# A change to a kernel

A Trainium2 kernel in Tile for eight cores. Each change is traced through the code before it is run; then its result is given, and at the end why.

## The inputs

From the reference program:

~~~python
D_MODEL = 2048
BATCH = 1
SEQ = 128
DEPTH = 1
DEC_BATCH = 1
DEC_SEQ = 512
PAST_LEN = 256
GRID_W = 64
S5_WIDTH = D_MODEL // 2
S5_GROUP = 16
S5_GROUPS = S5_WIDTH // S5_GROUP
S5_STATE = 64
DT_MIN = 0.001
DT_MAX = 0.1
SC_WIDTH = D_MODEL // 4
SC_K = 3
CF_WIDTH = D_MODEL // 4
CF_K = 31
N_BRANCH = 3
SPLITS = (S5_WIDTH, S5_WIDTH + SC_WIDTH, S5_WIDTH + 2 * SC_WIDTH, S5_WIDTH + 3 * SC_WIDTH,
          S5_WIDTH + 3 * SC_WIDTH + 2 * CF_WIDTH)
IN_COLS = SPLITS[-1] + N_BRANCH * D_MODEL
N_KEYS = 128
N_EXPERTS = N_KEYS * N_KEYS
PEER_HEADS = 8
PEER_TOPK = 16
PEER_QDIM = 256
PEER_CHUNK = 128
ALPHA = (2 * DEPTH) ** 0.25
BETA = (8 * DEPTH) ** -0.25
LN_EPS = 1e-6
kernel_name = "hybrid_s5_conv_peer_diffusion_step"
_first_inputs = setup_float32
_narrow_inputs = setup_float32
~~~

The reference program's inputs, by name, type and shape, before any split over the cores:

~~~text
x_prompt: bfloat16 [1, 128, 2048]
x_sample: bfloat16 [1, 512, 2048]
state_ssm: bfloat16 [1, 1, 2, 64, 64, 2]
c: bfloat16 [1, 2048]
c_ctx: bfloat16 [2048]
w_mod: bfloat16 [1, 2048, 12288]
b_mod: bfloat16 [1, 12288]
w_in: bfloat16 [1, 2048, 9728]
s5_lam_re: bfloat16 [1, 2, 64, 64]
s5_lam_im: bfloat16 [1, 2, 64, 64]
s5_log_dt: bfloat16 [1, 2, 64]
s5_b_re: bfloat16 [1, 2, 64, 64, 16]
s5_b_im: bfloat16 [1, 2, 64, 64, 16]
s5_c_re: bfloat16 [1, 2, 64, 16, 64]
s5_c_im: bfloat16 [1, 2, 64, 16, 64]
s5_d: bfloat16 [1, 1024]
s5_w_glu: bfloat16 [1, 1024, 1024]
sc_conv_w: bfloat16 [1, 3, 512]
sc_conv_b: bfloat16 [1, 512]
cf_conv_w: bfloat16 [1, 31, 512]
cf_conv_b: bfloat16 [1, 512]
cf_ln_g: bfloat16 [1, 512]
cf_ln_b: bfloat16 [1, 512]
w_pa: bfloat16 [1, 1024, 2048]
w_pb: bfloat16 [1, 512, 2048]
w_pc: bfloat16 [1, 512, 2048]
w_o: bfloat16 [1, 2048, 2048]
ln1_g: bfloat16 [1, 2048]
ln1_b: bfloat16 [1, 2048]
peer_w_q: bfloat16 [1, 2048, 2048]
peer_k1: bfloat16 [1, 128, 128]
peer_k2: bfloat16 [1, 128, 128]
peer_u: bfloat16 [1, 16384, 2048]
peer_v: bfloat16 [1, 16384, 2048]
ln2_g: bfloat16 [1, 2048]
ln2_b: bfloat16 [1, 2048]
~~~

## The kernel

This version passes the check below. Parts that the changes do not touch are left out, as marked.

~~~python
from contextlib import ExitStack
import numpy as np
import concourse.bass as bass
from concourse import mybir
BF = mybir.dt.bfloat16
F32 = mybir.dt.float32
U16 = mybir.dt.uint16
ALU = mybir.AluOpType
ACTF = mybir.ActivationFunctionType
AX = mybir.AxisListType
RG = [list(range(8))]
ALL = ("core_a", "core_b", "hbm")
# ... lines 13 to 53 left out
def _build(tc, ins, outs, dbg=None):
    nc = tc.nc
    V, S, G, T, SP = nc.vector, nc.scalar, nc.gpsimd, nc.tensor, nc.sync
    if dbg is None:
        def dbg(name, ap):
            return None
    def exch(out, inp, stream=None, **kw):
        with tc.collective(replica_groups=RG, shared_outs=[out], sems=1, stream=stream) as cc:
            (r,) = cc.sems
            inc = cc.remote_dma_broadcast_einops(out, inp, remote_sem=r, **kw)
            return cc.wait_inc(r, inc, acquire=[out])
    AG = "R p f -> S p R f"
    def rscat(out, inp, pat, stream=None):
        with tc.collective(replica_groups=RG, shared_outs=[out], shared_ins=[inp], sems=1, stream=stream) as cc:
# ... lines 68 to 71 left out
    def lnexp(after):
        with tc.issue_after(after.ins):
            S.preload_act_table_set(LNEXP)
    def after(i, j):
        tc.add_manual_dep(i.ins, j.ins.name, mybir.DependencyInfo(mybir.DependencyClass.Sync, mybir.DependencyReason.DATA), reason="order of loads")
    def rsq(ap):
        S.activation(ap, ap, ACTF.Ln)
        S.activation(ap, ap, ACTF.Exp, scale=-0.5)
    def bci(ap, n):
        return ap.unsqueeze(len(ap.shape)).to_broadcast(list(ap.shape) + [n])
# ... lines 82 to 84 left out
    SEG = ([(0, 0, 40)], [(0, 0, 24), (1, 24, 40)])
    root = ExitStack()
    with root:
        def pool(stk, name, bufs=1, **kw):
            return stk.enter_context(tc.tile_pool(name=name, bufs=bufs, **kw))
        psum = pool(root, "psum", 1, space=bass.MemoryType.PSUM)
        def pst_(tag, bufs, dt):
            return psum.tile([128, 512 if dt == F32 else 1024], dt, tag=tag, bufs=bufs, name=tag)
        def mm(dt=F32):
            return pst_("mm", 4, dt)
        def sm(dt=F32):
            return pst_("sm", 1, dt)
        def tpp(dt=BF):
            return pst_("tp", 1, dt)
# ... lines 99 to 101 left out
        bigp = pool(root, "big")
        resp = pool(root, "res")
        pagp = pool(root, "pages")
        def page():
            return pagp.tile([128, 16, 256], BF, tag="w", bufs=6, name="pg")
# ... lines 107 to 110 left out
        ordered.enter_context(tc.manual_schedule(engines={mybir.EngineType.PE, mybir.EngineType.Activation, mybir.EngineType.DVE, mybir.EngineType.SP, mybir.EngineType.Pool}))
# ... lines 112 to 114 left out
        sp5 = pool(rst, "sp5", side="right")
        def x8(name):
            return sp5.tile([128, 2304], F32, tag="x8", bufs=1, name=name)
        def x4(name):
            return sp5.tile([128, 2048], BF, tag="x4", bufs=2, name=name)
# ... lines 120 to 123 left out
        xin = x4("xin")
        pes = x4("pes")
        pid = SP.partition_id()
        idf = const.tile([128, 128], F32, name="idf")
        V.memset(idf[:], 1.0)
        G.affine_select(idf[:], idf[:], pattern=[[-1, 128]], compare_op=ALU.is_equal, fill=0.0, base=0, channel_multiplier=1)
        S.dma_start(out=xin[0:64, :], in_=ins["x_sample"][0, :, :])
        S.dma_start(out=xin[64:80, :], in_=ins["x_prompt"][0, :, :])
        prow = mixp.tile([112, 128], BF, name="prow")
        prow2 = mixp.tile([64, 128], BF, name="prow2")
        S.dma_start(out=prow[0:16, :], in_=ins["c"][0, :].rearrange("(k p) -> k p", p=128))
        S.dma_start(out=prow[16:32, :], in_=ins["c_ctx"][:].rearrange("(k p) -> k p", p=128))
        S.preload_act_table_set(LNEXP)
        SP.dma_start(out=pes[0:80, :], in_=petab[bass.ds(pid * 80, 80), :])
        wmodv = ins["w_mod"][0, :, :].rearrange("(k p) c -> p k c", p=128)
        def load_wmod(s):
            w = page()
# ... lines 141 to 155 stand in the diff
            SP.dma_start(out=Bn[:, i, :, :].rearrange("q (d g) s -> q d g s", d=2),
                         in_=ins["s5_b_" + n][0, :, :, :, :].rearrange("d (gp g) p s -> (g p) d gp s", g=2))
        for i, n in enumerate(("re", "im")):
            SP.dma_start(out=Cn[:, i, :, :], in_=ins["s5_c_" + n][0, :, :, :, :].rearrange("d g s p -> (g s) d p"))
        cvr = sp5.tile([34, 128], BF, name="cvr")
        V.memset(cvr[:], 0.0)
        G.dma_start(out=cvr[0:31, 0:64], in_=ins["cf_conv_w"][0, :, :])
        G.dma_start(out=cvr[14:17, 64:128], in_=ins["sc_conv_w"][0, :, :])
        G.dma_start(out=cvr[31:32, 0:64], in_=ins["cf_conv_b"][0:1, :])
        G.dma_start(out=cvr[31:32, 64:128], in_=ins["sc_conv_b"][0:1, :])
        G.dma_start(out=prow[108:109, :], in_=ins["s5_d"][0, :].rearrange("(k p) -> k p", p=128))
        G.dma_start(out=cvr[32:33, 0:64], in_=ins["cf_ln_g"][0:1, :])
        G.dma_start(out=cvr[33:34, 0:64], in_=ins["cf_ln_b"][0:1, :])
        for i, n in enumerate(("ln1_g", "ln1_b", "ln2_g", "ln2_b")):
            G.dma_start(out=prow2[16 * i:16 + 16 * i, :], in_=ins[n][0, :].rearrange("(k p) -> k p", p=128))
        winv = ins["w_in"][0, :, :].rearrange("(k p) c -> p k c", p=128)
        def load_win(pieces, dep=None):
            w = page()
            o = 0
            for base, n in pieces:
                ld = SP.dma_start(out=w[:, :, o:o + n], in_=winv[:, :, bass.ds(pid * n + base, n)])
                if dep is not None:
                    after(ld, dep)
                o += n
            return w
# ... lines 181 to 184 left out
        oneb = const.tile([128, 1], BF, name="oneb")
        V.memset(oneb[:], 1.0)
# ... lines 187 to 190 left out
        def small(name, n=8):
            return sp5.tile([128, n], F32, name=name)
# ... lines 193 to 199 left out
        pm = sp5.tile([128, 2], F32, name="pm")
        G.memset(pm[:], 0.0)
        G.memset(pm[0:64, 0:1], 1.0)
        G.memset(pm[64:128, 1:2], 1.0)
        KT = [abp.tile([128, 4, 128], BF, name=f"KT{g}") for g in range(4)]
        for g in range(4):
            G.memset(KT[g][:], 0.0)
        pads = abp.tile([128, 15 + 512 + 15], BF, name="pads")
        padp = abp.tile([128, 15 + 128 + 15], BF, name="padp")
        G.memset(pads[:], 0.0)
        G.memset(padp[:], 0.0)
# ... lines 211 to 229 stand in the diff
        mv = sp5.tile([80, 2], F32, name="mv")
        s5hd = sp5.tile([8, 2, 128], BF, name="s5hd")
        s5tb = sp5.tile([8, 2, 64], BF, name="s5tb")
        V.tensor_copy(s5tb[:], bci(s5t[:], 64))
        V.bn_aggr(mv[:], st[:])
        V.tensor_copy(s5hd[:], s5h[:].rearrange("a (b r) -> a r b", r=2))
        rs0 = sp5.tile([80, 1], F32, name="rs0")
# ... lines 237 to 240 left out
        modown = const.tile([128, 6, 2, 2], F32, name="modown")
        def modmm(s):
            w = wm[s]
            ps = mm()
            for m in range(2):
# ... lines 246 to 261 stand in the diff
        psb = mm()
# ... lines 263 to 268 stand in the diff
        ang = small("ang")
        tt(lrd[:], lr, dtt[:], ALU.mult)
        tt(ang[:], li, dtt[:], ALU.mult)
        modmm(1)
        modmm(0)
        mag = small("mag")
        S.activation(mag[:], lrd[:], ACTF.Exp)
        rho = abp.tile([128, 8], F32, name="rho")
        S.activation(rho[:], lrd[:], ACTF.Exp, scale=8.0)
        modA = resp.tile([128, 8, 2, 4], F32, name="modA")
        exch(modA[:].rearrange("p r s m -> p r (s m)"), modown[:, 0:2, :, :].rearrange("p s m c -> p (s m c)"), repeat=AG)
        tps = []
        for half in range(2):
            tp = utp()
            for kk in range(8):
                k = half * 8 + kk
                T.transpose(tp[:, kk * 80:(kk + 1) * 80], xh[:, k * 128:(k + 1) * 128], idb[0:80, 0:80])
            tps.append(tp)
        xT = [resp.tile([128, 16, 40], F32, name=f"xT{h}") for h in range(2)]
        def xt_part(q):
            tp = mm()
            for kk in range(4):
                k = q * 4 + kk
                T.transpose(tp[:, kk * 80:(kk + 1) * 80], xs[:, k * 128:(k + 1) * 128], idf[0:80, 0:80])
            for h in range(2):
                S.activation(xT[h][:, q * 4:q * 4 + 4, :], tp[:, 0:320].rearrange("q (k f) -> q k f", k=4)[:, :, h * 40:h * 40 + 40], ACTF.Copy, scale=ALPHA)
# ... lines 295 to 301 stand in the diff
        c2 = TWO_PI - c1
        V.scalar_tensor_tensor(ang[:], nr[:], -c1, ang[:], op0=ALU.mult, op1=ALU.add)
        V.scalar_tensor_tensor(ang[:], nr[:], -c2, ang[:], op0=ALU.mult, op1=ALU.add)
        V.tensor_scalar(ang[:], ang[:], 3.1415925, -3.1415925, op0=ALU.min, op1=ALU.max)
        shf = small("shf")
# ... lines 307 to 312 stand in the diff
        tt(t0[:], li, li, ALU.mult)
        tt(den[:], den[:], t0[:], ALU.add)
        V.reciprocal(den[:], den[:])
        ps = sm()
        idsel = idb[:].rearrange("q (gp g s) -> q gp g s", g=2, s=16)
        for i in range(2):
            for d in range(2):
                for g in range(2):
                    T.matmul(ps[64 * g:64 * g + 64, (i * 2 + d) * 64:(i * 2 + d) * 64 + 64], lhsT=Cn[:, i, d, :], rhs=idsel[:, :, g, :], start=True, stop=True)
        Cc = sp5.tile([128, 2, 8, 16], F32, name="Cc")
        nCi = sp5.tile([128, 8, 16], F32, name="nCi")
        Cr, Ci = Cc[:, 0, :, :], Cc[:, 1, :, :]
        S.copy(Cc[:].rearrange("q i d s -> q (i d s)"), ps[:, 0:256])
        S.activation(nCi[:], Ci, ACTF.Copy, scale=-1.0)
# ... lines 327 to 331 left out
        apr = sp5.tile([128, 9, 8], F32, name="apr")
        api = sp5.tile([128, 9, 8], F32, name="api")
# ... lines 334 to 336 left out
        tt(apr[:, 1, :], mag[:], cs[:], ALU.mult)
        ptmp = [sp5.tile([128, 4, 8], F32, name=f"pt{i}") for i in range(2)]
        for n in (1, 2, 4):
            cmul(apr[:, n + 1:2 * n + 1, :], api[:, n + 1:2 * n + 1, :], apr[:, 1:n + 1, :], api[:, 1:n + 1, :],
                 bcm(apr[:, n, :], 1, n), bcm(api[:, n, :], 1, n), ptmp[0][:, 0:n, :], ptmp[1][:, 0:n, :])
# ... lines 342 to 365 stand in the diff
        tt(t1[:], am1[:], li, ALU.mult)
        tt(zr[:], zr[:], t0[:], ALU.add)
        tt(zi[:], zi[:], t1[:], ALU.subtract)
        tt(zr[:], zr[:], den[:], ALU.mult)
        tt(zi[:], zi[:], den[:], ALU.mult)
        bbr = sp5.tile([128, 8, 16], F32, name="bbr")
        bbi = sp5.tile([128, 8, 16], F32, name="bbi")
# ... lines 373 to 378 stand in the diff
        wglu = mixp.tile([128, 8, 128], BF, name="wglu")
        SP.dma_start(out=wglu[:], in_=ins["s5_w_glu"][0, :, :].rearrange("(k p) c -> p k c", p=128))
        def t5(name):
            return abp.tile([128, 2, 8, 80], F32, tag="t5", bufs=5, name=name)
        E80 = t5("E80")
        bgt = x8("bgt")
        big = [bgt[:, i * 1152:(i + 1) * 1152].rearrange("q (k d s) -> q k d s", k=9, d=8) for i in range(2)]
        gtm = [t5(f"gtm{i}")[:].rearrange("q a b c -> q (a b c)")[:, 0:1152].rearrange("q (k d s) -> q k d s", k=9, d=8) for i in range(2)]
        M1 = [x4(f"M1{i}")[:].rearrange("q (k d g s) -> q k d g s", k=8, d=8, g=2) for i in range(2)]
        M2 = [abp.tile([128, 9, 8, 2, 16], BF, name=f"M2{i}") for i in range(2)]
        def expand(dst, src, nk):
            for g in range(2):
                S.activation(dst[:, 0:nk, :, g, :].rearrange("q k d s -> q (k d) s"), src[:, 0:nk, :, :].rearrange("q k d s -> q (k d) s"),
                             ACTF.Copy, scale=pm[:, g:g + 1])
        def apb(x, nk):
            return bci(x[:, 0:nk, :], 16)
        def axb(x, nk):
            return bcm(x[:], 1, nk)
        def m2s(i, k, d):
            return M2[i][:, k, 4 * d:4 * d + 4, :, :].rearrange("q gp g s -> q (gp g s)")
        def m1s(i, k, d):
            return M1[i][:, k, 4 * d:4 * d + 4, :, :].rearrange("q gp g s -> q (gp g s)")
        M1T = abp.tile([128, 2, 2, 8, 128], BF, name="M1T")
        def m1t(i):
            for d in range(2):
                tp = (tpp if d else sm)(BF)
                for k in range(8):
                    T.transpose(tp[:, k * 128:(k + 1) * 128], m1s(i, k, d), idb[:])
                S.copy(M1T[:, i, d, :, :].rearrange("q k c -> q (k c)"), tp[:])
        dg = abp.tile([128, 31, 128], BF, name="dg")
        def dgs(a, b_):
            for t in range(a, b_):
                S.activation(dg[:, t, :], idb[:], ACTF.Copy, scale=cvp[:, t:t + 1])
        dgs(0, 26)
        tt(big[0][:, 0:8], apb(apr, 8), axb(bbr, 8), ALU.mult)
        tt(big[1][:, 0:8], apb(api, 8), axb(bbi, 8), ALU.mult)
        tt(big[0][:, 0:8], big[0][:, 0:8], big[1][:, 0:8], ALU.subtract)
        d0 = abp.tile([128, 8, 80], F32, name="d0")
        tt(gtm[0][:, 0:8], apb(apr, 8), axb(bbi, 8), ALU.mult, G)
        tt(gtm[1][:, 0:8], apb(api, 8), axb(bbr, 8), ALU.mult, G)
        tt(gtm[0][:, 0:8], gtm[0][:, 0:8], gtm[1][:, 0:8], ALU.add, G)
        G.tensor_copy(d0[:], bci(rho[:], 80))
        G.memset(d0[:, :, 0:1], 0.0)
        G.memset(d0[:, :, 64:65], 0.0)
        expand(M1[0], big[0], 8)
        tt(big[0], apb(apr, 9), bcm(Cr, 1, 9), ALU.mult, G)
        tt(big[1], apb(api, 9), bcm(nCi[:], 1, 9), ALU.mult, G)
        tt(big[0], big[0], big[1], ALU.add, G)
# ... lines 427 to 430 left out
        et = [sp5.tile([128, 8, 32], F32, name=f"et{i}") for i in range(2)]
        for n in (1, 2, 4, 8, 16, 32):
            cmul(E80[:, 0, :, n:2 * n], E80[:, 1, :, n:2 * n], E80[:, 0, :, 0:n], E80[:, 1, :, 0:n],
                 bci(E80[:, 0, :, n - 1], n), bci(E80[:, 1, :, n - 1], n), et[0][:, :, 0:n], et[1][:, :, 0:n])
# ... lines 435 to 440 left out
        for i in range(2):
            h0 = (h0r, h0i)[i]
            G.tensor_copy(Hb[:, i, 0:4, 0], h0[:, 0:4])
            G.memset(Hb[:, i, 0:4, 64:65], 0.0)
            G.tensor_copy(Hb[:, i, 4:8, 64], h0[:, 4:8])
            G.memset(Hb[:, i, 4:8, 80:81], 0.0)
        dmat = sp5.tile([128, 128], BF, name="dmat")
        utst = ExitStack()
        def proj(w, c0, n, h, po=0):
            ps = mm()
            for k in range(16):
                T.matmul(ps[po:po + n, 0:320], lhsT=w[:, k, c0:c0 + n], rhs=Hh[h][:, :, k, :], start=k == 0, stop=k == 15)
            return ps
# ... lines 454 to 475 left out
        def gate(h, b, m):
            pg = proj(gw[b], m * 128, 128, h)
            S.activation(gt[:, b * 2 + m, h], pg[:, 0:320], ACTF.Tanh, scale=0.5)
# ... lines 479 to 495 left out
        Rin = t5("Rin")
        rt = t5("rt")
        def dgn(x, i, gp):
            return x[:, i, :, :].rearrange("q (d g) n -> q d g n", d=2)[:, :, gp, :]
        for gp in range(4):
            sp_ = (utp if gp < 2 else mm)(F32)
            for i in range(2):
                for d in range(2):
                    uu = (u, ur)[d]
                    for j in range(8):
                        k = 7 - j if d == 0 else j
                        T.matmul(sp_[:, (i * 2 + d) * 80:(i * 2 + d) * 80 + 80], lhsT=M1T[32 * gp:32 * gp + 32, i, d, k, :],
                                 rhs=uu[32 * gp:32 * gp + 32, j, :], start=j == 0, stop=j == 7, tile_position=(32 * gp, 0))
            def sv(i):
                return sp_[:, i * 160:i * 160 + 160].rearrange("q (d n) -> q d n", d=2)
            V.tensor_tensor(dgn(Rin, 0, gp), sv(0), dgn(E80, 0, gp), op=ALU.mult)
            V.tensor_tensor(dgn(rt, 0, gp), sv(1), dgn(E80, 1, gp), op=ALU.mult)
            V.tensor_tensor(dgn(Rin, 1, gp), sv(1), dgn(E80, 0, gp), op=ALU.mult)
            V.tensor_tensor(dgn(rt, 1, gp), sv(0), dgn(E80, 1, gp), op=ALU.mult)
        dgs(26, 31)
        expand(M2[0], big[0], 9)
# ... lines 517 to 522 left out
        Rs = t5("Rs")
# ... lines 524 to 526 left out
        modmm(2)
        wm[3] = load_wmod(3)
        wo = page()
        SP.dma_start(out=wo[:], in_=ins["w_o"][0, :, :].rearrange("(k p) c -> p k c", p=128))
        wp = page()[:].rearrange("q a b -> q (a b)").rearrange("q (i k c) -> q i k c", i=2, k=8)
        wpz, wpa = wp[:, 0], wp[:, 1]
        SP.dma_start(out=wpz[0:64], in_=ins["w_pc"][0, :, :].rearrange("(k p) c -> p k c", p=64))
        SP.dma_start(out=wpz[64:128], in_=ins["w_pb"][0, :, :].rearrange("(k p) c -> p k c", p=64))
        SP.dma_start(out=wpa, in_=ins["w_pa"][0, :, :].rearrange("(k p) c -> p k c", p=128))
# ... lines 536 to 543 left out
        dbg("Hs", Hs[:])
        def kgroup(grp):
            ps = (sm, tpp)[grp % 2](F32)
            for q in range(4):
# ... lines 548 to 552 left out
                if tau >= 0:
                    lst.append((0, tau))
                if tau <= 0:
                    lst.append((1, -tau))
                mms = [(m1s(i, 0, d), m2s(i, k, d)) for d, k in lst for i in range(2)]
                if tau == 0:
                    mms.append((dmat[:], idb[:]))
                for n, (a, b_) in enumerate(mms):
                    T.matmul(ps[:, q * 128:(q + 1) * 128], lhsT=a, rhs=b_, start=n == 0, stop=n == len(mms) - 1)
            nq = 4 if grp < 3 else 3
            for g in range(4):
                s = slice(32 * g, 32 * g + 32)
                (V.tensor_copy if grp in (1, 2) else S.copy)(KT[grp][s, 0:nq, s], ps[s, 0:nq * 128].rearrange("q (t c) -> q t c", t=nq)[:, :, s])
        def hbs():
            for i in range(2):
                S.copy(Hb[:, i, 0:4, 1:64], Hs[:, i, 0:4, 0:63])
                S.copy(Hb[:, i, 0:4, 65:81], Hs[:, i, 0:4, 64:80])
                S.copy(Hb[:, i, 4:8, 63::-1], Hs[:, i, 4:8, 0:64])
                S.copy(Hb[:, i, 4:8, 79:64:-1], Hs[:, i, 4:8, 64:79])
                V.tensor_copy(stt[:, :, i], Hs[:, i, :, 79])
        stt = resp.tile([128, 8, 2], BF, name="stt")
        pcs, pcp = mm(), mm()
# ... lines 575 to 582 stand in the diff
        zf = zf_[0:64, 0].rearrange("q a b -> q (a b)").rearrange("q (h r f) -> q h r f", h=2, r=8)
# ... lines 584 to 589 stand in the diff
                S.activation(zf[:, h, :, f0:f1], pv[0:64], ACTF.Identity, bias=cvp[0:64, 31:32])
# ... lines 591 to 601 stand in the diff
            return py[jh][p0:p1, a * 80:b * 80]
        for ti in [7] + [x for x in range(15) if x != 7]:
            tau = ti - 7
            for jh in range(2):
                lo = max(4 * jh, tau, 0)
                hi = min(4 * jh + 4, 8 + min(tau, 0))
                if lo >= hi:
                    continue
                T.matmul(yview(0, 128, jh, lo - 4 * jh, hi - 4 * jh), lhsT=KT[ti // 4][:, ti % 4, :], rhs=u[:, lo - tau:hi - tau, :].rearrange("q j n -> q (j n)"),
                         start=first[jh], stop=False, skip_group_check=True)
                first[jh] = False
        for j in range(8):
            for d in range(2):
                for i in range(2):
                    for gp in range(4):
                        k = j + 1 if d == 0 else 8 - j
# ... lines 618 to 631 stand in the diff
        yah = [mixp.tile([128, 320], BF, name=f"yah{h}") for h in range(2)]
        yst = ExitStack()
        yap = pool(yst, "yap", side="right", reuse_waits="tile")
        YA = []
        for h in range(2):
            yv = ya[h][:].rearrange("q (r c j) -> q r c j", r=8, j=8)
            for jh in range(2):
                pv = py[jh][:, 0:320].rearrange("q (j n) -> q n j", j=4)
                sv_ = pv[:, 0:64, :].rearrange("q (r c) j -> q r c j", c=8)
                if h == 0:
                    S.activation(yv[:, :, :, 4 * jh:4 * jh + 4], sv_[:, :, 0:5, :], ACTF.Gelu_apprx_tanh)
                else:
                    S.activation(yv[:, :, 0:3, 4 * jh:4 * jh + 4], sv_[:, :, 5:8, :], ACTF.Gelu_apprx_tanh)
                    S.activation(yv[:, :, 3:5, 4 * jh:4 * jh + 4], pv[:, 64:80, :].rearrange("q (r c) j -> q r c j", c=2), ACTF.Gelu_apprx_tanh)
            YAh = yap.tile([128, 8, 320], BF, name=f"YA{h}")
            exch(YAh[:], ya[h][:], stream=f"s{h}", repeat=AG)
# ... lines 648 to 654 stand in the diff
                pz = mm()
                T.matmul(pz[0:64, 0:320], lhsT=ones1[0:8, 0:64], rhs=zsa[:, (2 * i + h) * 320:(2 * i + h + 1) * 320], start=True, stop=True)
                pzb.append(pz)
        zmv = t5("zmv")[0:64].rearrange("q a b c -> q a (b c)")
        for h in range(2):
            zm, zv = zmv[:, 0, h * 320:h * 320 + 320], zmv[:, 1, h * 320:h * 320 + 320]
            mk = S.activation(zm, pzb[h][0:64, 0:320], ACTF.Copy, scale=1.0 / 512)
            V.tensor_tensor(zv, zm, zm, op=ALU.mult)
            V.scalar_tensor_tensor(zv, pzb[2 + h][0:64, 0:320], 1.0 / 512, zv, op0=ALU.mult, op1=ALU.subtract)
            V.tensor_scalar(zv, zv, 0.0, EPS, op0=ALU.max, op1=ALU.add)
        S.preload_act_table_set(LNEXP)
        rsq(zmv[:, 1])
        S.preload_act_table_set("gelu_apprx_tanh_and_others")
        for h in range(2):
# ... lines 669 to 673 left out
            S.activation(zm, zz, ACTF.Tanh, scale=0.5)
            V.tensor_scalar(zz, zz, 0.5, None, op0=ALU.mult)
            V.scalar_tensor_tensor(zy[h][0:64].rearrange("q r f -> q (r f)"), zm, 1.0, zz, op0=ALU.add, op1=ALU.mult)
        dbg("zy0", zy[0][:])
# ... lines 678 to 680 left out
        def b5(name):
            return cp.tile([128, 8, 320], BF, tag="b5", bufs=6, name=name)
        ZY = []
        for h in range(2):
            Z = b5(f"ZY{h}")
            exch(Z[:], zy[h][:].rearrange("q r f -> q (r f)"), stream="z", repeat=AG)
            ZY.append(Z)
        Y2 = []
        def glu(h):
            pgl = mm()
            for k in range(8):
                T.matmul(pgl[:, 0:320], lhsT=wglu[:, k, :], rhs=YA[h][:, k, :], start=k == 0, stop=k == 7)
            y2t = cp.tile([128, 320], BF, tag="y2t", bufs=2, name="y2t")
            S.activation(y2t[:], pgl[:, 0:320], ACTF.Tanh, scale=0.5)
            y2 = cp.tile([128, 320], BF, tag="y2", bufs=2, name="y2")
            V.scalar_tensor_tensor(y2[:], y2t[:], 1.0, yah[h][:], op0=ALU.add, op1=ALU.mult)
# ... lines 697 to 705 stand in the diff
        V.tensor_copy(par[:, 32:96], psl_[:, 0:64])
        modmm(5)
        modB = resp.tile([128, 8, 3, 4], F32, name="modB")
        mq = resp.tile([128, 3, 2, 16], F32, name="mq")
# ... lines 710 to 717 stand in the diff
            G.tensor_copy(ge[i][:], bci(x, 40))
        me = [[cp.tile([128, 16, 40], BF, name=f"me{h}{i}") for i in range(2)] for h in range(2)]
        def stats(ps, vb, sb):
            for k in range(16):
                T.matmul(ps[:, 0:40], lhsT=onesD[:], rhs=vb[:, k, :], start=k == 0, stop=k == 15)
            for k in range(16):
                T.matmul(ps[:, 40:80], lhsT=onesD[:], rhs=sb[:, k, :], start=k == 0, stop=k == 15)
        def rstd(ps, tm):
            V.tensor_scalar(tm[:, 1, :], ps[:, 0:40], -1.0, None, op0=ALU.mult)
            V.tensor_tensor(tm[:, 0, :], tm[:, 1, :], ps[:, 0:40], op=ALU.mult)
            V.scalar_tensor_tensor(tm[:, 0, :], ps[:, 40:80], EPS, tm[:, 0, :], op0=ALU.add, op1=ALU.add)
            V.tensor_scalar(tm[:, 0, :], tm[:, 0, :], EPS, None, op0=ALU.max)
            rsq(tm[:, 0, :])
        def norm(v, vn, ps, tm, d_):
            rstd(ps, tm)
# ... lines 733 to 735 left out
        def merge(h):
            for m in range(2):
                pb_, pc_ = mm(), mm()
                for k in range(8):
                    T.matmul(pc_[:, 0:320], lhsT=wpz[0:64, k, m * 128:m * 128 + 128], rhs=ZY[h][0:64, k, :], start=k == 0, stop=k == 7)
                    T.matmul(pb_[:, 0:320], lhsT=wpz[64:128, k, m * 128:m * 128 + 128], rhs=ZY[h][64:128, k, :], start=k == 0, stop=k == 7)
                mt = [cp.tile([128, 320], F32, tag=f"mt{i}", bufs=2, name=f"mt{i}") for i in range(2)]
                V.scalar_tensor_tensor(mt[0][:], gt[:, 2 + m, h], 1.0, pb_[:, 0:320], op0=ALU.add, op1=ALU.mult)
                V.scalar_tensor_tensor(mt[1][:], gt[:, 4 + m, h], 1.0, pc_[:, 0:320], op0=ALU.add, op1=ALU.mult)
                V.tensor_tensor(mt[0][:], mt[0][:], mt[1][:], op=ALU.add)
                pa_ = mm()
                for k in range(8):
                    T.matmul(pa_[:, 0:320], lhsT=wpa[:, k, m * 128:m * 128 + 128], rhs=Y2[h][:, k, :], start=k == 0, stop=k == 7)
                V.scalar_tensor_tensor(mt[1][:], gt[:, 0 + m, h], 1.0, pa_[:, 0:320], op0=ALU.add, op1=ALU.mult)
                mg = cp.tile([128, 320], BF, tag="mg", bufs=2, name="mg")
                V.tensor_tensor(mg[:], mt[0][:], mt[1][:], op=ALU.add)
                M = b5(f"MG{h}{m}")
                exch(M[:], mg[:], stream=f"s{m}", repeat=AG)
                MG[h][m] = M
# ... lines 755 to 758 left out
        def out_proj(h):
            ys = cp.tile([128, 8, 2, 40], BF, tag="ys", bufs=2, name="ys")
            for mo in range(2):
                po = mm()
                for n_ in range(16):
                    m, r = n_ // 8, n_ % 8
                    T.matmul(po[:, 0:320], lhsT=wo[:, r * 2 + m, mo * 128:mo * 128 + 128], rhs=MG[h][m][:, r, :], start=n_ == 0, stop=n_ == 15)
                for c, f0, f1 in SEG[h]:
                    S.activation(ys[:, :, mo, f0:f1], po[:, 0:320].rearrange("q (r f) -> q r f", r=8)[:, :, f0:f1], ACTF.Copy, scale=gth[:, mo, c:c + 1])
            yr = cp.tile([128, 8, 2, 40], BF, tag="yr", bufs=2, name="yr")
            exch(yr[:].rearrange("p r m f -> p r (m f)"), ys[:].rearrange("p r m f -> p r (m f)"), stream=f"s{h}", rearrange="R p S f -> S p R f")
            yrs[h] = yr
        lns = [None, None]
        def lnt(h):
            vb = cp.tile([128, 16, 40], BF, tag="vb", bufs=2, name="vb")
            sb = cp.tile([128, 16, 40], BF, tag="sb", bufs=2, name="sb")
            tm = cp.tile([128, 2, 40], F32, tag="tm", bufs=2, name="tm")
            return vb, sb, tm, (sm() if h == 0 else tpp(F32))
        def ln_a(h):
            V.tensor_tensor(xT[h][:], xT[h][:], yrs[h][:].rearrange("q r m f -> q (r m) f"), op=ALU.add)
            vb, sb, tm, ps = lnt(h)
            S.activation(sb[:], xT[h][:], ACTF.Square)
            V.tensor_copy(vb[:], xT[h][:])
            stats(ps, vb, sb)
            S.preload_act_table_set(LNEXP)
            lns[h] = ps, tm
        def ln_b(h):
            ps, tm = lns[h]
            vb, sb, tm2, ps2 = None, None, None, None
            d_ = xT[h]
            rstd(ps, tm)
            vb = cp.tile([128, 16, 40], BF, tag="vb", bufs=2, name="vb")
# ... lines 791 to 794 left out
            dbg(f"x1{h}", vb[:])
            sb = cp.tile([128, 16, 40], BF, tag="sb", bufs=2, name="sb")
            S.activation(sb[:], vb[:], ACTF.Square)
            tm2 = cp.tile([128, 2, 40], F32, tag="tm", bufs=2, name="tm")
            ps2 = sm() if h == 0 else tpp(F32)
            stats(ps2, vb, sb)
            x1[h] = resp.tile([128, 16, 40], F32, name=f"x1{h}")
            G.tensor_scalar(x1[h][:], vb[:], ALPHA, None, op0=ALU.mult)
            lns[h] = ps2, tm2, vb
        def ln_c(h):
            ps, tm, vb = lns[h]
            h2s = resp.tile([128, 16, 40], BF, name=f"h2s{h}")
            norm(vb, h2s, ps, tm, xT[h])
            V.tensor_tensor(h2s[:], h2s[:], me[h][1][:], op=ALU.mult)
            V.tensor_tensor(h2s[:], h2s[:], me[h][0][:], op=ALU.add)
            Hx = bigp.tile([128, 8, 16, 40], BF, tag="big", bufs=2, name=f"H2{h}")
            exch(Hx[:].rearrange("p r k f -> p r (k f)"), h2s[:].rearrange("p k f -> p (k f)"), stream=f"s{h}", repeat=AG)
            dbg(f"H2{h}", Hx[:])
            H2[h] = Hx
            h2ss[h] = h2s
        def ut_tile(ut, j, ev=(0, 1)):
            us = ustp.tile([128, D], BF, tag="us", bufs=2, name="us")
            SP.dma_start(out=us[:], in_=ins["peer_u"][0, j * 128:(j + 1) * 128, :])
            for half in range(2):
                tp = utp()
                for kk in range(8):
                    k = half * 8 + kk
                    T.transpose(tp[:, kk * 128:(kk + 1) * 128], us[:, k * 128:(k + 1) * 128], idb[:])
                (S.copy if ev[half] else V.tensor_copy)(ut[:, half * 8:half * 8 + 8, :], tp[:].rearrange("q (k c) -> q k c", k=8))
        UT = {}
        upg = {}
        def uts(*js, ev=(0, 1)):
            for j in js:
                if j < 6:
                    t = utbp.tile([128, 16, 128], BF, name=f"ut{j}")[:]
                else:
                    if j % 2 == 0:
                        upg[0] = page()
                    t = upg[0][:, :, 128 * (j % 2):128 * (j % 2) + 128]
                UT[j] = t
                ut_tile(t, j, ev)
        merge(0)
        for s in range(3):
            V.tensor_scalar(mq[:, s, :, :].rearrange("q c (r m) -> q r m c", m=2), modB[:, :, s, :].rearrange("q r (m c) -> q r m c", m=2),
                            1.0 if s == 1 else 0.0, None, op0=ALU.add)
        for h in range(2):
# ... lines 841 to 869 stand in the diff
        pst = ExitStack()
        pp = pool(pst, "pp", reuse_waits="tile")
        def t10(name):
            return pp.tile([128, 8, 16, 40], BF, tag="t10", bufs=5, name=name)
        kr = pp.tile([128, 2, 128], BF, name="kr")
        SP.dma_start(out=kr[:, 0, :], in_=ins["peer_k1"][0, :, :])
        SP.dma_start(out=kr[:, 1, :], in_=ins["peer_k2"][0, :, :])
        kT = pp.tile([128, 2, 128], BF, name="kT")
        tp = utp()
        for i in range(2):
            T.transpose(tp[:, i * 128:i * 128 + 128], kr[:, i, :], idb[:])
        V.tensor_copy(kT[:].rearrange("q a b -> q (a b)"), tp[:, 0:256])
        iof = pp.tile([128, 128], F32, name="iof")
        G.iota(iof[:], pattern=[[1, 128]], base=0, channel_multiplier=0, allow_small_or_imprecise_dtypes=True)
        ioT = pp.tile([128, 128, 8], BF, name="ioT")
        S.copy(ioT[:], bci(iof[:], 8))
        io54 = pp.tile([128, 54, 16], BF, name="io54")
        S.copy(io54[:], bci(iof[:, 0:54], 16))
        qT = pp.tile([128, 2, 640], BF, name="qT")
        sc = pp.tile([128, 5, 2, 128], F32, name="sc")
        def scores(i):
            psc = mm()
            for m in range(2):
                T.matmul(psc[:, m * 128:m * 128 + 128], lhsT=qT[:, m, i * 128:i * 128 + 128], rhs=kT[:, m, :], start=True, stop=True)
            S.copy(sc[:, i].rearrange("q a b -> q (a b)"), psc[:, 0:256])
        for h in range(2):
            for m in range(2):
                pq = mm()
                for k in range(16):
                    T.matmul(pq[:, 0:320], lhsT=wq[:, k, m * 128:m * 128 + 128], rhs=H2[h][:, :, k, :], start=k == 0, stop=k == 15)
                S.copy(qT[:, m, h * 320:h * 320 + 320], pq[:, 0:320])
# ... lines 901 to 903 left out
        exch(sA[:], stt[:].rearrange("q a r -> q (a r)"), stream="z", repeat=AG)
        sO = pp.tile([128, 2, 8, 4, 2], BF, name="sO")
        for d in range(2):
            S.copy(sO[:, d], sA[:, :, d * 8:d * 8 + 8].rearrange("q r (gp i) -> q r gp i", i=2))
        for d in range(2):
            SP.dma_start(out=outs[2][0, 0, d, :, :, :].rearrange("(rgp g) p i -> (g p) rgp i", g=2),
                         in_=sO[:, d].rearrange("q r gp i -> q (r gp) i"))
# ... lines 911 to 913 left out
        for i in range(5):
            tws = [pp.tile([128, 128], F32, tag="tw", bufs=2, name="tw") for _ in range(2)]
# ... lines 916 to 930 left out
        def pairs(dst, src):
            o = 0
            for a0, na, nb in rows:
                n = na * nb
                V.tensor_tensor(dst[:, :, o:o + n].rearrange("q i (a b) -> q i a b", a=na),
                                bci(src[:, 0, :, a0:a0 + na], nb), bcm(src[:, 1, :, 0:nb], 2, na), op=ALU.add)
# ... lines 937 to 1127 left out
~~~

## The check

Each version is built for the chip and then run in the instruction-level simulator with its race detector on. The run must end, and the outputs must be finite and agree with the reference within bounds. A version can fail by a data race, a semaphore race, a deadlock, NaN or inf, wrong values, a read of memory that it has not written, or a refusal by the build. The simulator fills memory that was never written with NaN and refuses most reads of bytes that still belong to an earlier tile. Tile gives a tile its slot at its first write; tiles of one tag take their slots in the order in which the code first writes them, while other ready work may be reordered; a deadlock over slots is found when the kernel is built. The race detector takes semaphore waits and drains, with what follows from them, as order. Queue order serves between TensorE's matmuls and transposes, except in the row-tile case below; on another engine it does not order a compute instruction's write after an earlier compute instruction's read, whatever the distance. It also counts as data races, when nothing orders them, two engines on one PSUM bank and 32-partition quadrant, reads included; two matmuls from different row tiles of one tiling mode into one bank and quadrant; and two Pool instructions in which different Q7 cores both read or both write the same 16 partitions, the cores being counted from each operand's start partition. A wait on an engine's compute instruction covers its earlier compute instructions. Most reads of SBUF or PSUM bytes last written under another tensor's name are refused, padding included.

## Change 1, to the kernel above

~~~diff
--- before.py
+++ after.py
@@ -141,15 +141,15 @@
             SP.dma_start(out=w[:], in_=wmodv[:, :, bass.ds(pid * 256 + s * 2048, 256)])
             return w
         wm = {1: load_wmod(1)}
-        SP.dma_start(out=prow[96:108, :], in_=ins["b_mod"][0, :].rearrange("(s c) -> s c", s=6)[:, bass.ds(pid * 256, 256)].rearrange("s (k p) -> s k p", p=128))
         s5l = sp5.tile([16, 128], BF, name="s5l")
         for i, n in enumerate(("s5_lam_re", "s5_lam_im")):
-            SP.dma_start(out=s5l[8 * i:8 * i + 8, :], in_=ins[n][0, :, :, :].rearrange("d (gp g) p -> (d gp) (g p)", g=2))
+            G.dma_start(out=s5l[8 * i:8 * i + 8, :], in_=ins[n][0, :, :, :].rearrange("d (gp g) p -> (d gp) (g p)", g=2))
         s5t = sp5.tile([8, 2], BF, name="s5t")
-        SP.dma_start(out=s5t[:], in_=ins["s5_log_dt"][0, :, :].rearrange("d (gp g) -> (d gp) g", g=2))
+        G.dma_start(out=s5t[:], in_=ins["s5_log_dt"][0, :, :].rearrange("d (gp g) -> (d gp) g", g=2))
         s5h = sp5.tile([8, 256], BF, name="s5h")
-        SP.dma_start(out=s5h[:], in_=ins["state_ssm"][0, 0, :, :, :, :].rearrange("d (gp g) p r -> (d gp) (g p r)", g=2))
+        G.dma_start(out=s5h[:], in_=ins["state_ssm"][0, 0, :, :, :, :].rearrange("d (gp g) p r -> (d gp) (g p r)", g=2))
         wm[0] = load_wmod(0)
+        SP.dma_start(out=prow[96:108, :], in_=ins["b_mod"][0, :].rearrange("(s c) -> s c", s=6)[:, bass.ds(pid * 256, 256)].rearrange("s (k p) -> s k p", p=128))
         Bn = sp5.tile([128, 2, 8, 16], BF, name="Bn")
         Cn = sp5.tile([128, 2, 2, 64], BF, name="Cn")
         for i, n in enumerate(("re", "im")):
@@ -211,19 +211,19 @@
         par = const.tile([128, 112], F32, name="par")
         ps = mm()
         T.matmul(ps[:, 0:32], lhsT=prow[0:32, :], rhs=idb[0:32, 0:32], start=True, stop=True)
+        xsf = x8("xs")
+        xs = xsf[0:80, 0:2048]
+        V.tensor_tensor(xs[:], xin[0:80, :], pes[0:80, :], op=ALU.add)
         V.tensor_copy(par[:, 0:32], ps[:, 0:32])
         cT = const.tile([128, 2, 16], BF, name="cT")
         sct = const.tile([128, 32], F32, name="sct")
         V.tensor_scalar(sct[:], par[:, 0:32], -1.0, 80.0, op0=ALU.mult, op1=ALU.min)
         S.activation(sct[:], sct[:], ACTF.Exp)
-        xsf = x8("xs")
-        xs = xsf[0:80, 0:2048]
-        V.tensor_tensor(xs[:], xin[0:80, :], pes[0:80, :], op=ALU.add)
-        V.tensor_scalar(sct[:], sct[:], 1.0, None, op0=ALU.add)
         st = sp5.tile([80, 4, 6], F32, name="st")
         V.bn_stats(st[:, 0, :], xs[:, 0:512])
+        V.bn_stats(st[:, 1, :], xs[:, 512:1024])
+        V.tensor_scalar(sct[:], sct[:], 1.0, None, op0=ALU.add)
         V.reciprocal(sct[:], sct[:])
-        V.bn_stats(st[:, 1, :], xs[:, 512:1024])
         V.tensor_tensor(cT[:].rearrange("q a b -> q (a b)"), sct[:], par[:, 0:32], op=ALU.mult)
         for i in (2, 3):
             V.bn_stats(st[:, i, :], xs[:, i * 512:(i + 1) * 512])
@@ -246,16 +246,14 @@
                 for k in range(16):
                     T.matmul(ps[:, 2 * m:2 * m + 2], lhsT=w[:, k, m * 128:(m + 1) * 128], rhs=cT[:, :, k], start=k == 0, stop=k == 15)
             V.tensor_tensor(modown[:, s, :, :], ps[:, 0:4].rearrange("q (m c) -> q m c", m=2), bci(bmod[:, 2 * s:2 * s + 2], 2), op=ALU.add)
-        ps = tpp(F32)
+        ps5 = ps = tpp(F32)
         T.matmul(ps[:, 0:16], lhsT=s5l[:], rhs=idb[0:16, 0:16], start=True, stop=True)
         T.matmul(ps[:, 32:40], lhsT=s5tb[:].rearrange("a b c -> a (b c)"), rhs=idb[0:8, 0:8], start=True, stop=True)
         T.matmul(ps[:, 16:24], lhsT=s5hd[:, 0, :], rhs=idb[0:8, 0:8], start=True, stop=True)
         T.matmul(ps[:, 24:32], lhsT=s5hd[:, 1, :], rhs=idb[0:8, 0:8], start=True, stop=True)
         s5c = abp.tile([128, 40], F32, name="s5c")
-        V.tensor_copy(s5c[:], ps[:, 0:40])
         lr, li, h0r, h0i = s5c[:, 0:8], s5c[:, 8:16], s5c[:, 16:24], s5c[:, 24:32]
         dtt = small("dtt")
-        S.activation(dtt[:], s5c[:, 32:40], ACTF.Exp)
         psv = mm()
         T.matmul(psv[:, 0:34], lhsT=cvr[0:34, :], rhs=idb[0:34, 0:34], start=True, stop=True)
         cvp = abp.tile([128, 34], F32, name="cvp")
@@ -263,6 +261,8 @@
         T.matmul(psb[:, 0:13], lhsT=prow[96:109, :], rhs=idb[96:109, 96:109], start=True, stop=True)
         xh = xin[0:80, :]
         V.tensor_scalar(xh, xs, mv[:, 0:1], rs0[:, 0:1], op0=ALU.subtract, op1=ALU.mult)
+        V.tensor_copy(s5c[:], ps5[:, 0:40])
+        S.activation(dtt[:], s5c[:, 32:40], ACTF.Exp)
         V.tensor_copy(par[:, 96:109], psb[:, 0:13])
         V.tensor_copy(cvp[:], psv[:, 0:34])
         lrd = small("lrd")
@@ -295,7 +295,7 @@
         nr = small("nr")
         MAGIC = 12582912.0
         nrm_ = V.tensor_scalar(nr[:], ang[:], 1.0 / TWO_PI, MAGIC, op0=ALU.mult, op1=ALU.add)
-        wu = load_win([(0, 128), (1024, 64)], dep=nrm_)
+        wu = load_win([(0, 128)], dep=nrm_)
         V.tensor_scalar(cvp[0:64, 0:31], cvp[0:64, 0:31], 0.5, None, op0=ALU.mult)
         V.tensor_scalar(nr[:], nr[:], MAGIC, None, op0=ALU.subtract)
         c1 = 6.28125
@@ -307,6 +307,24 @@
         S.activation(shf[:], ang[:], ACTF.Sin, scale=0.5)
         sn = small("sn")
         snm = S.activation(sn[:], ang[:], ACTF.Sin)
+        mp = resp.tile([128, 2, 2, 16], F32, name="mp")
+        for s in range(2):
+            V.tensor_scalar(mp[:, s, :, :].rearrange("q c (r m) -> q r m c", m=2), modA[:, :, s, :].rearrange("q r (m c) -> q r m c", m=2),
+                            float(s), None, op0=ALU.add)
+        hs = sp5.tile([128, 2, 16, 40], BF, name="hs")
+        Hh = []
+        for h in range(2):
+            ops = [(half, c, f0, f1) for half in range(2) for c, f0, f1 in SEG[h]]
+            for half, c, f0, f1 in ops:
+                i_ = tps[half][:, 0:640].rearrange("q (k f) -> q k f", k=8)[:, :, h * 40 + f0:h * 40 + f1]
+                V.tensor_tensor(hs[:, h, half * 8:half * 8 + 8, f0:f1], i_, bci(mp[:, 1, c, half * 8:half * 8 + 8], f1 - f0), op=ALU.mult)
+            for half, c, f0, f1 in ops:
+                o = hs[:, h, half * 8:half * 8 + 8, f0:f1]
+                V.tensor_tensor(o, o, bci(mp[:, 0, c, half * 8:half * 8 + 8], f1 - f0), op=ALU.add)
+            Hx = bigp.tile([128, 8, 16, 40], BF, tag="big", bufs=2, name=f"H{h}")
+            Hmark = exch(Hx[:].rearrange("p r k f -> p r (k f)"), hs[:, h].rearrange("p k f -> p (k f)"), stream=f"s{h}", repeat=AG)
+            dbg(f"H{h}", Hx[:])
+            Hh.append(Hx)
         den = small("den")
         t0 = small("t0")
         tt(den[:], lr, lr, ALU.mult)
@@ -342,24 +360,6 @@
         am1 = small("am1")
         V.tensor_scalar(am1[:], apr[:, 1, :], -1.0, None, op0=ALU.add)
         zr, zi, t1 = small("zr"), small("zi"), small("t1")
-        mp = resp.tile([128, 2, 2, 16], F32, name="mp")
-        for s in range(2):
-            V.tensor_scalar(mp[:, s, :, :].rearrange("q c (r m) -> q r m c", m=2), modA[:, :, s, :].rearrange("q r (m c) -> q r m c", m=2),
-                            float(s), None, op0=ALU.add)
-        hs = sp5.tile([128, 2, 16, 40], BF, name="hs")
-        Hh = []
-        for h in range(2):
-            ops = [(half, c, f0, f1) for half in range(2) for c, f0, f1 in SEG[h]]
-            for half, c, f0, f1 in ops:
-                i_ = tps[half][:, 0:640].rearrange("q (k f) -> q k f", k=8)[:, :, h * 40 + f0:h * 40 + f1]
-                V.tensor_tensor(hs[:, h, half * 8:half * 8 + 8, f0:f1], i_, bci(mp[:, 1, c, half * 8:half * 8 + 8], f1 - f0), op=ALU.mult)
-            for half, c, f0, f1 in ops:
-                o = hs[:, h, half * 8:half * 8 + 8, f0:f1]
-                V.tensor_tensor(o, o, bci(mp[:, 0, c, half * 8:half * 8 + 8], f1 - f0), op=ALU.add)
-            Hx = bigp.tile([128, 8, 16, 40], BF, tag="big", bufs=2, name=f"H{h}")
-            Hmark = exch(Hx[:].rearrange("p r k f -> p r (k f)"), hs[:, h].rearrange("p k f -> p (k f)"), stream=f"s{h}", repeat=AG)
-            dbg(f"H{h}", Hx[:])
-            Hh.append(Hx)
         tt(zr[:], am1[:], lr, ALU.mult)
         tt(t0[:], api[:, 1, :], li, ALU.mult)
         tt(zi[:], api[:, 1, :], lr, ALU.mult)
@@ -373,6 +373,8 @@
         bt0 = sp5.tile([128, 8, 16], F32, name="bt0")
         bt1 = sp5.tile([128, 8, 16], F32, name="bt1")
         bbm = cmul(bbr[:], bbi[:], Bn[:, 0, :, :], Bn[:, 1, :, :], bci(zr[:], 16), bci(zi[:], 16), bt0[:], bt1[:])
+        ld = SP.dma_start(out=wu[:, :, 128:192], in_=winv[:, :, bass.ds(pid * 64 + 1024, 64)])
+        after(ld, bbm)
         wg_ = load_win([(2560, 64), (1536, 64), (3072, 64), (2048, 64)], dep=bbm)
         gw = {b_: load_win([(3584 + 2048 * b_, 256)], dep=bbm) for b_ in (1, 2, 0)}
         wm[2] = load_wmod(2)
@@ -575,8 +577,6 @@
         for t in range(31):
             T.matmul(pcs[:], lhsT=dg[:, t, :], rhs=pads[:, t:t + 512], start=t == 0, stop=t == 30)
             T.matmul(pcp[:, 0:128], lhsT=dg[:, t, :], rhs=padp[:, t:t + 128], start=t == 0, stop=t == 30)
-        modmm(3)
-        wm[4] = load_wmod(4)
         hbs()
         zy = [mixp.tile([128, 8, 40], BF, name=f"zy{h}") for h in range(2)]
         zf_ = t5("zf")
@@ -584,6 +584,9 @@
         zb = abp.tile([64, 2, 2, 320], BF, name="zb")
         kgroup(1)
         kgroup(0)
+        modmm(3)
+        wm[4] = load_wmod(4)
+        gate(0, 1, 0)
         for h in range(2):
             for c, f0, f1 in SEG[h]:
                 pv = pcp[:, 0:128].rearrange("q (r f) -> q r f", r=8) if c else pcs[:].rearrange("q (r f) -> q r f", r=8)[:, :, 40 * h:40 * h + f1]
@@ -591,11 +594,20 @@
                 V.scalar_tensor_tensor(zy[h][64:128, :, f0:f1], pv[64:128], cvp[64:128, 31:32], scb[64:128, h].rearrange("q (r f) -> q r f", r=8)[:, :, f0:f1], op0=ALU.add, op1=ALU.mult)
         kgroup(2)
         kgroup(3)
-        modmm(4)
-        wm[5] = load_wmod(5)
         zff = zf.rearrange("q h r f -> q (h r f)")
         V.tensor_copy(zb[:, 0].rearrange("q h f -> q (h f)"), zff)
         S.activation(zb[:, 1].rearrange("q h f -> q (h f)"), zff, ACTF.Square)
+        zst = t5("zst")[0:1].rearrange("p a b c -> p (a b c)")
+        for i in range(2):
+            for h in range(2):
+                pz = mm()
+                T.matmul(pz[0:1, 0:320], lhsT=oneb[0:64, 0:1], rhs=zb[:, i, h, :], start=True, stop=True)
+                (V.tensor_copy if h else S.copy)(zst[:, (2 * i + h) * 320:(2 * i + h + 1) * 320], pz[0:1, 0:320])
+        zsa = t5("zsa")[0:8].rearrange("p a b c -> p (a b c)")
+        exch(zsa, zst, stream="z", repeat="R p f -> S (R p) f")
+        gate(0, 1, 1)
+        modmm(4)
+        wm[5] = load_wmod(5)
         py = [utp(F32), utp(F32)]
         first = [True, True]
         def yview(p0, p1, jh, a, b):
@@ -618,14 +630,6 @@
                         rhs = Hb[:, i, 4 * d + gp, 0:80] if d == 0 else Hb[:, i, 4 * d + gp, 1:81]
                         T.matmul(yview(32 * gp, 32 * gp + 32, j // 4, j % 4, j % 4 + 1), lhsT=M2[i][:, k, 4 * d + gp, :, :].rearrange("q g s -> q (g s)"),
                                  rhs=rhs, start=False, stop=(d == 1 and i == 1), tile_position=(0, 32 * gp), skip_group_check=True)
-        zst = t5("zst")[0:1].rearrange("p a b c -> p (a b c)")
-        for i in range(2):
-            for h in range(2):
-                pz = mm()
-                T.matmul(pz[0:1, 0:320], lhsT=oneb[0:64, 0:1], rhs=zb[:, i, h, :], start=True, stop=True)
-                (V.tensor_copy if h else S.copy)(zst[:, (2 * i + h) * 320:(2 * i + h + 1) * 320], pz[0:1, 0:320])
-        zsa = t5("zsa")[0:8].rearrange("p a b c -> p (a b c)")
-        exch(zsa, zst, stream="z", repeat="R p f -> S (R p) f")
         rst.close()
         utbp = pool(utst, "utb", side="right", reuse_waits="tile")
         ya = [mixp.tile([128, 320], BF, name=f"ya{h}") for h in range(2)]
@@ -648,7 +652,7 @@
             YA.append(YAh)
             V.tensor_scalar(yah[h][:], ya[h][:], 0.5, None, op0=ALU.mult)
         dbg("ya0", ya[0][:])
-        gate(0, 1, 0)
+        gate(0, 2, 0)
         pzb = []
         for i in range(2):
             for h in range(2):
@@ -697,9 +701,9 @@
             Y = b5(f"Y2{h}")
             exch(Y[:], y2[:], stream=f"s{h}", repeat=AG)
             Y2.append(Y)
-        gate(0, 1, 1)
+        gate(0, 2, 1)
         glu(0)
-        gate(0, 2, 0)
+        gate(0, 0, 0)
         glu(1)
         psl_ = sm()
         T.matmul(psl_[:, 0:64], lhsT=prow2[:], rhs=idb[0:64, 0:64], start=True, stop=True)
@@ -710,8 +714,6 @@
         exch(modB[:].rearrange("p r s m -> p r (s m)"), modown[:, 3:6, :, :].rearrange("p s m c -> p (s m c)"), stream="z", repeat=AG)
         gth = resp.tile([128, 2, 2], F32, name="gth")
         V.tensor_scalar(gth[:], modown[:, 2, :, :], 0.5, None, op0=ALU.mult)
-        gate(0, 2, 1)
-        gate(0, 0, 0)
         gate(0, 0, 1)
         ge = [cp.tile([128, 16, 40], BF, name=f"ge{i}") for i in range(2)]
         for i, x in enumerate((g1, b1)):
@@ -841,29 +843,25 @@
             for i in range(2):
                 for c, f0, f1 in SEG[h]:
                     G.tensor_copy(me[h][i][:, :, f0:f1], bci(mq[:, i, c, :], f1 - f0))
-        gate(1, 1, 0)
-        gate(1, 1, 1)
-        gate(1, 2, 0)
+        for b in (1, 2, 0):
+            for m in range(2):
+                gate(1, b, m)
+        merge(1)
         out_proj(0)
-        gate(1, 2, 1)
-        gate(1, 0, 0)
-        gate(1, 0, 1)
+        uts(0)
         ln_a(0)
-        merge(1)
-        uts(0)
+        out_proj(1)
         ln_b(0)
         uts(1, 2)
+        ln_a(1)
         ln_c(0)
-        out_proj(1)
-        uts(3, 4, 5)
-        ln_a(1)
-        uts(6, 7)
+        uts(3, 4)
         ln_b(1)
-        uts(8, 9)
+        uts(5, 6, 7)
         wq = page()
         SP.dma_start(out=wq[:], in_=ins["peer_w_q"][0, :, :].rearrange("(k p) c -> p k c", p=128))
         ln_c(1)
-        uts(10, 11, 12, 13, 14, 15)
+        uts(8, 9, 10, 11, 12, 13, 14, 15)
         cs_.close()
         mixs.close()
         yst.close()
~~~

### Trace

1. Diff in order.
 - Head: `prow[96:108]` loads after `load_wmod(0)`; the `s5l`, `s5t`, `s5h` loads go from SP to Pool.
 - DVE: `xs` and `bn_stats` 1 move up.
 - `ps5`: the read of the `tp` bank (`s5c`), with `dtt` after it, moves below `xh`.
 - `wu`: its page is filled by two DMAs, the second after `bbm`.
 - `mp`, `hs` and both H exchanges move up to just after `snm`.
 - `modmm(3)`, `modmm(4)` and the `wm[4]`, `wm[5]` loads move down; gates (0,1,0) and (0,1,1) move up; `zst`/`zsa` (tag `t5`, stream `z`) move before `py`.
 - Remaining gates are reassigned.
 - Tail: gates of h=1, `merge(1)`, `out_proj`, `ln_*` and `uts` are reordered.

2. Head loads. `s5l` is written on rows 0:8 and 8:16, `s5t` on 8 rows and `s5h` on 8 rows, all before their readers `s5tb`, `s5hd` and the matmul on `s5l[:]`. Both sides take the same tensors, and the other parameters (`cvr`) already go through Pool with bf16 tiles. Plain copies are legal there. `prow` rows 96:108 (SP) and row 108 (Pool) are disjoint, and `prow[96:109, :]` is read much later by the `psb` matmul. Nothing reads them in between.

3. DVE reordering. `xs` needs `xin` and `pes`, whose DMAs are issued above, and `x8` has one slot first written here. `sct` still goes `tensor_scalar`, `Exp`, `+1.0`, `reciprocal`, product with `par`. All four `bn_stats` rows precede `bn_aggr`. Data order is unchanged.

4. `ps5`. Could another `tp` tile be wanted before the copy, with one buffer? Between `ps5 = ps = tpp(F32)` and `V.tensor_copy(s5c[:], ps5[:, 0:40])` the code takes only `psv` and `psb`, both `mm()`. Name `ps` is not used for the read, so rebinding is harmless. `s5c` is written before `tt(lrd[:], lr, dtt[:], ...)`, and `dtt` by `Exp` after `s5c`. `lr`, `li`, `h0r`, `h0i` are views made early and emit no read. Closed.

5. `wu`. The old piece (1024, 64) put columns `pid*64+1024` at offset 128; the new DMA writes `wu[:, :, 128:192]` from `bass.ds(pid * 64 + 1024, 64)`. Identical bytes, same tile name. `after(ld, bbm)` takes arguments in the order `load_win` uses. SP then waits for `bbm` before `wg_`, which had `dep=bbm` anyway. Does `bbm` depend on something behind this DMA? It needs `Bn` (loaded), `zr`, `zi` and DVE work, none of which needs `wu`. Its readers by `proj` come later, after `proj` is defined. No cycle.

6. H exchange earlier. `mp` reads `modA`, exchanged above after `modmm(1)` and `modmm(0)`. `hs` reads `tps[0]`, `tps[1]`, transposed above from `xh`. Segments: h=0 covers f 0:40; h=1 covers 0:24 and 24:40, for both halves, so every element of `hs` is written before `exch`. DVE now stalls on `modA` before `den`; `modA` needs only earlier instructions on all eight cores, so the stall ends. `t0`, `den`, `zr` are still created before use. Streams `s0` and `s1` carry H first, as they did.

7. PSUM `mm`, four buffers, around the conv. `pcs`, `pcp` hold two. `kgroup(1)` uses `tp`, `kgroup(0)` uses `sm`. `modmm(3)` takes the third, read by DVE; `gate(0, 1, 0)` the fourth, read by ACT's `Tanh`. Their readers stand before the pcs/pcp readers on DVE and ACT, and need only PE work already issued: `wm[3]` was loaded after `modmm(2)`, `gw[1]` earlier, `Hh[0]` by the exchange. Next come the pcs/pcp reads, `kgroup(2)` and `kgroup(3)`, then four `pz` tiles. At that point all four slots have had their readers issued: modmm, gate, pcs and pcp. PE waits; ACT and DVE do not wait for PE's later work. `gate(0, 1, 1)` and `modmm(4)` then reuse slots from `pz` copies. The cross-engine release wait also keeps an old read and a new matmul off one bank together.

8. `gt`. Is it available for the earlier gate? Its definition is in an unprinted line, but it must stand before the old first call, and every line from the conv to that call is printed without one; so it precedes both. Whether its pool is open cannot be read directly, and nothing printed opens a fitting pool in between.

9. `zst`, `zsa`, five `t5` slots. `zb` is written by DVE (copy) and ACT (`Square`) immediately above; `oneb` is set long before. `zst` gets four 320-wide pieces, 1280 in all, the tile's 2·8·80 floats. Which older `t5` tile might still be needed? Printed readers of `Hs` are in `hbs()`, before. `zf` stays live in both versions. The skipped `py` block reads `KT`, `u`, `Hb`, `M2`, which are shown or used as non-`t5` tiles where printed. Order of first writes stays zf, zst, zsa, zmv. Stream `z` stays zsa, ZY, modB, sA.

10. Pages, six slots. With gw 1, 2, 0, `wo` and `wp` live, one slot carries wm3, wm4, wm5 in turn; each load follows the `modmm` that frees its predecessor. SP waits for PE only, and PE does not need the later load. Closed.

11. Gates. h=0: (1,0), (1,1), (2,0), (2,1), (0,0), (0,1), six, all before `merge(0)`. h=1: the loop over b in (1, 2, 0) gives six before `merge(1)`.

12. Tail, tag `b5`, six slots: ZY0, ZY1, Y20, Y21, MG00, MG01 fill them. MG10 and MG11 need two freed, and `merge(0)` ended the reads of ZY0 and Y20. So `merge(1)` before `out_proj(0)` does not need MG0's release. `out_proj(0)` then reads MG00, MG01.

13. Layer-norm tags. `vb` (2): ln_a(0) #1, ln_b(0) #2, ln_a(1) #3 takes #1's slot, whose stats were issued; ln_c(0) reads #2; ln_b(1) #4 follows it. `tm` is first written in `rstd`: ln_b(0), ln_c(0), ln_b(1), ln_c(1), matching creation order. `sb` is consumed by `stats` each time. PSUM: h=0 on `sm`, h=1 on `tpp`, so ln_a(1) before ln_c(0) does not collide. `yrs[1]` is set by `out_proj(1)` before `ln_a(1)`. `H20` takes H0's slot, last read by the h=0 gates.

14. `uts`: 0; 1,2; 3,4; 5,6,7; 8 to 15 is every j once. Page pairs 6/7, 8/9 up to 14/15 give five pages, plus `wq`, six. The gw pages, `wp` and `wo` are finished by then (`out_proj(1)` precedes). SP's `wq` load before `us` of 8 waits on nothing later.

15. Weighing. No fault appears in the printed lines. The riskiest new access is the early `zst`/gate group while pcs and pcp are held; it closes because the reads of modmm(3), gate, pcs and pcp all come before the first `pz` in each engine's order. Residual doubt lies in unprinted `t5` readers and the pool of `gt`. The forecast is a pass.

Verdict before the run: it passes the check (chance of passing: 80 in 100).

### Result

The version passed the check.

## Why change 1 passed

A near version deadlocked:

~~~text
concourse.bass_interp.DeadlockException: Deadlock detected!
Tile us_2193 (needed by I-2194, InstDMACopy from kernel.py::819) is waiting for a slot of tag 'us' (without tag= or offset=, a tile's tag is its name) of pool 'ust' (bufs=2); all of that tag's slots are held by us_2014, us_2170.
Tile mm_1494 (needed by I-1495, InstMatmult from kernel.py::454) is waiting for a slot of tag 'mm' (without tag= or offset=, a tile's tag is its name) of pool 'psum' (bufs=4); all of that tag's slots are held by mm_1486, mm_1488, mm_1490, mm_1492.
If the tiles on a line above must be live at the same time, raise bufs= for their tag or give some of them another tag.
[cut]
~~~

From that version to this one:

~~~diff
--- before.py
+++ after.py
@@ -653,4 +653,5 @@
             V.tensor_scalar(yah[h][:], ya[h][:], 0.5, None, op0=ALU.mult)
         dbg("ya0", ya[0][:])
+        gate(0, 2, 0)
         pzb = []
         for i in range(2):
@@ -659,5 +660,4 @@
                 T.matmul(pz[0:64, 0:320], lhsT=ones1[0:8, 0:64], rhs=zsa[:, (2 * i + h) * 320:(2 * i + h + 1) * 320], start=True, stop=True)
                 pzb.append(pz)
-        gate(0, 2, 0)
         zmv = t5("zmv")[0:64].rearrange("q a b c -> q a (b c)")
         for h in range(2):
~~~

The place where this could most easily have broken is the group of four `pz` tiles kept in `pzb`. Tag `mm` has four buffers (`pst_("mm", 4, dt)`), and this group fills all of them before the first printed read, `mk = S.activation(zm, pzb[h][0:64, 0:320], ...)`.

Here `gate(0, 2, 0)` stands before `pzb = []`. Its `Tanh` is therefore ahead of `mk` on ScalarE, so the fourth `pz` can have the gate's slot. The kernel before the change had `gate(0, 1, 0)` at that place.

The near version called the gate after the four `pz`. Its matmul then wants a fifth `mm`. `mk` stands behind the gate's `Tanh` on ScalarE, and that `Tanh` waits for this matmul. The DVE reads of `pzb[2 + h]` need `zv`, which comes from `zm`, so no slot is freed.

That fits the message: mm_1494, for a matmul in `proj`, waits while mm_1486, mm_1488, mm_1490 and mm_1492 hold the tag. These are likely the four `pz`. The waiting `us` tile is likely a result: the transposes of us_2014 and us_2170, which hold the two slots, stand behind the blocked matmul on TensorE.

The rule comes from the code (`bufs=4`, `manual_schedule`) and the message; the Trainium skill's PSUM page adds ScalarE's strict FIFO. The deadlock is found at build, so nothing reaches a chip.

The trace in hindsight. The forecast was right. Step 7 comes nearest to the count that decides: it rightly runs the four `mm` slots through the earlier `zst` group, where the readers of `modmm(3)`, `gate(0, 1, 0)`, `pcs` and `pcp` are all issued before the first `pz`. The same count was not run at the second group, `pzb`, where the near version broke. Step 11 only counts the gates and does not place `gate(0, 2, 0)` against those four tiles, and step 15 names the `zst` group as the riskiest.

Steps 8 and 9 rested on left-out lines: the pool of `gt` and the unprinted `t5` readers. The pass settles both for the check, as it does the page and `b5` counts of steps 10, 12 and 14.

To carry over. When calls that take a PSUM tile move around a group that fills every buffer of that tag, check that each call stands before the group or after the group's first releasing read in each engine's order. Do the count at every such group, not only at the one that moved.
